# A change to a kernel

A Trainium2 kernel in Tile for eight cores. Each change is traced through the code before it is run; then its result is given, and at the end why.

## The inputs

From the reference program:

~~~python
D_MODEL = 1024
BATCH = 1
SEQ = 1024
DEPTH = 1
GRID_W = 64
CTX_LEN = 256
HEAD_DIM = 64
W_SC = D_MODEL // 4
W_NA = D_MODEL // 2
NA_HEADS = W_NA // HEAD_DIM
W_CF = D_MODEL // 4
D_MIX = W_SC + W_NA + W_CF
SC_K = 3
CF_K = 31
NA_ROWS = 8
NA_COLS = 16
NORM_EPS = 1e-6
LN_EPS = 1e-5
PROJ_SIZES = [W_SC] * 4 + [W_NA] * 4 + [W_CF] * 3
PROJ_SPLITS = [int(s) for s in np.cumsum(PROJ_SIZES)[:-1]]
D_PROJ = int(sum(PROJ_SIZES))
kernel_name = "hybrid_conv_natten_conformer_dit"
_first_inputs = setup_float32
_narrow_inputs = setup_float32
_drawn_inputs = setup_float32
def setup_float32(seed: int = 0) -> dict:
    key = jax.random.key(0)
    ks = jax.random.split(key, 16)
    f32 = jnp.float32
    nrm = lambda k, shape, s: (jax.random.normal(k, shape, f32) * s).astype(f32)
    return {
        "x": nrm(ks[0], (BATCH, SEQ, D_MODEL), 1.0),
        "c": nrm(ks[1], (BATCH, D_MODEL), 1.0),
        "ctx": nrm(ks[2], (BATCH, CTX_LEN, D_MODEL), 1.0),
        "c_ctx": nrm(ks[3], (D_MODEL,), 1.0),
        "norm_g": 1.0 + nrm(ks[4], (DEPTH, D_MODEL), 0.02),
        "w_ada": nrm(ks[5], (DEPTH, D_MODEL, 3 * D_MODEL), 0.5 * D_MODEL ** -0.5),
        "b_ada": nrm(ks[6], (DEPTH, 3 * D_MODEL), 0.02),
        "w_in": nrm(ks[7], (DEPTH, D_MODEL, D_PROJ), D_MODEL ** -0.5),
        "conv_sc": nrm(ks[8], (DEPTH, SC_K, W_SC), SC_K ** -0.5),
        "rpb": nrm(ks[9], (DEPTH, NA_HEADS, 2 * NA_ROWS - 1, 2 * NA_COLS - 1), 0.1),
        "conv_cf": nrm(ks[10], (DEPTH, CF_K, W_CF), CF_K ** -0.5),
        "conv_cf_b": nrm(ks[11], (DEPTH, W_CF), 0.02),
        "ln_cf_g": 1.0 + nrm(ks[12], (DEPTH, W_CF), 0.02),
        "ln_cf_b": nrm(ks[13], (DEPTH, W_CF), 0.02),
        "w_out": nrm(ks[14], (DEPTH, D_MIX, D_MODEL), D_MIX ** -0.5),
        "final_g": 1.0 + nrm(ks[15], (D_MODEL,), 0.02),
    }
def setup_float32(seed=0):
    import zlib
    import numpy as np
    out = dict(_first_inputs(seed))
    spreads = {}
    factors = {'ctx': 14.622,
     'norm_g': 8.0,
     'b_ada': 4.896,
     'rpb': 200.0,
     'conv_cf_b': 200.0,
     'ln_cf_g': 200.0,
     'ln_cf_b': 200.0,
     'final_g': 24.03,
     'c_ctx': 3.816,
     'conv_cf': 5.678}
    for name, (base, spread) in spreads.items():
        noise = np.random.default_rng([zlib.crc32(name.encode()), seed]).standard_normal(out[name].shape)
        drawn = base * np.exp(spread * noise) if base else spread * noise
        out[name] = __import__('jax').numpy.asarray(drawn.astype(out[name].dtype))
    for name, factor in factors.items():
        out[name] = (out[name] * factor).astype(out[name].dtype)
    return out
def setup_float32(seed=0):
    out = dict(_narrow_inputs(seed))
    wider = {'rpb': 12.0, 'ln_cf_g': 12.0, 'ln_cf_b': 10.6, 'final_g': 3.26}
    for name, times in wider.items():
        mean = out[name].mean()
        out[name] = (mean + times * (out[name] - mean)).astype(out[name].dtype)
    return out
def setup_float32(seed=0):
    import zlib
    import numpy as np
    out = dict(_drawn_inputs(seed))
    spreads = {}
    factors = {'ctx': 8.0, 'c_ctx': 8.0}
    for name, (base, spread) in spreads.items():
        noise = np.random.default_rng([zlib.crc32(name.encode()), seed]).standard_normal(out[name].shape)
        drawn = base * np.exp(spread * noise) if base else spread * noise
        out[name] = __import__('jax').numpy.asarray(drawn.astype(out[name].dtype))
    for name, factor in factors.items():
        out[name] = (out[name] * factor).astype(out[name].dtype)
    return out
def setup_inputs():
    return {k: jnp.asarray(v).astype(jnp.bfloat16) for k, v in setup_float32(0).items()}
~~~

## The kernel

This version passes the check below.

~~~python
import numpy as np
import concourse.bass as bass
from concourse import mybir
from concourse.masks import make_identity
from concourse.replica_groups import get_cc_xor_peer_info
BF = mybir.dt.bfloat16
FH = mybir.dt.float16
F32 = mybir.dt.float32
ACT = mybir.ActivationFunctionType
ALU = mybir.AluOpType
AX = mybir.AxisListType
ET = mybir.EngineType
G8 = [list(range(8))]
MESH = ("core_a", "core_b", "hbm")
NEG = -1.0e30
HS = 16.0
PAIRS = [
    (0, 0, 8, 7), (4, 0, 10, None), (8, 4, 10, None), (12, 8, 8, 3),
    (1, 0, 8, 6), (5, 1, 10, None), (9, 5, 10, None), (13, 8, 8, 2),
]
PADL = 64
ARMS = 512
def input_shard_spec():
    return {
        "x": (None, MESH, None),
        "ctx": (None, MESH, None),
        "w_ada": (None, None, MESH),
        "b_ada": (None, MESH),
        "rpb": (None, MESH, None, None),
        "conv_sc": (None, None, MESH),
        "conv_cf": (None, None, MESH),
        "conv_cf_b": (None, MESH),
    }
def _consts():
    c = np.zeros((128, 128 + 32 + 64 + 64), np.float32)
    for s in range(4):
        c[32 * s : 32 * s + 32, 32 * s : 32 * s + 32] = 1.0 / 256
        c[32 * s : 32 * s + 32, 128:160] = np.eye(32)
    for qc in range(64):
        cs = min(max(qc - 8, 0), 48)
        for a in range(2):
            c[64 * a + 63 - qc, 160 + cs : 160 + cs + 16] = 1.0
    c[:, 224:288] = (1.0 - c[:, 160:224]) * NEG
    return c
def kernel(tc, ins, outs):
    import ml_dtypes
    nc = tc.nc
    x, ctx, w_in, w_out = ins["x"][0], ins["ctx"][0], ins["w_in"][0], ins["w_out"][0]
    cst = nc.inline_tensor(_consts().astype(ml_dtypes.bfloat16), name="kconst")
    rpd = nc.dram_tensor("rpb_pad", [PADL + 465 + 111], BF)
    sb_cm = tc.sbuf_pool(name="sb", bufs=1)
    wk_cm = tc.sbuf_pool(name="wk", bufs=2)
    ps_cm = tc.psum_pool(name="ps", bufs=1)
    sched = tc.manual_schedule(engines={ET.PE, ET.DVE, ET.Activation, ET.Pool, ET.SP})
    with sb_cm as sb, wk_cm as wk, ps_cm as ps:
        sched.__enter__()
        def S_tile(name):
            return ps.tile([128, 1024], F32, name=name, tag="S", bufs=1)
        def PT_tile(name, shape, dt):
            return ps.tile(shape, dt, name=name, tag="PT", bufs=2)
        def Z_tile(name, shape, dt=F32):
            return ps.tile(shape, dt, name=name, tag="Z", bufs=2)
        def O_tile(name, shape, dt=F32):
            return ps.tile(shape, dt, name=name, tag="O", bufs=2)
        def T(name, shape, dt=F32):
            return sb.tile(shape, dt, name=name)
        dma = nc.sync.dma_start
        xb = T("xb", [128, 1024], BF)
        dma(out=xb[:], in_=x[:, :])
        ba = T("ba", [1, 384], BF)
        nc.scalar.dma_start(out=ba[:], in_=ins["b_ada"][:, :])
        ngr = T("ngr", [8, 128], BF)
        nc.scalar.dma_start(out=ngr[:], in_=ins["norm_g"][0].rearrange("(k p) -> k p", p=128))
        wa = T("wa", [128, 8, 384], BF)
        wav = ins["w_ada"][0].rearrange("(p k) n -> p k n", k=8)
        dma(out=wa[:, 0:4], in_=wav[:, 0:4, :])
        cc8 = T("cc8", [128, 2, 8], BF)
        dma(out=cc8[:, 0], in_=ins["c"][0].rearrange("(p k) -> p k", k=8))
        dma(out=cc8[:, 1], in_=ins["c_ctx"].rearrange("(p k) -> p k", k=8))
        dma(out=wa[:, 4:8], in_=wav[:, 4:8, :])
        pid = nc.sync.partition_id()
        wv = w_in.rearrange("(k p) n -> p k n", p=128)
        wna = T("wna", [128, 8, 4, 64], BF)
        wcf = T("wcf", [128, 8, 3, 32], BF)
        wsc = T("wsc", [128, 8, 4, 32], BF)
        off64, off32 = pid * 64, pid * 32
        def load_na(j, c0):
            dma(out=wna[:, :, j], in_=wv[:, :, c0 : c0 + 512][:, :, bass.ds(off64, 64)])
        def load_cf(j):
            dma(out=wcf[:, :, j], in_=wv[:, :, 3072 + 256 * j : 3328 + 256 * j][:, :, bass.ds(off32, 32)])
        def load_sc(j):
            dma(out=wsc[:, :, j], in_=wv[:, :, 256 * j : 256 * j + 256][:, :, bass.ds(off32, 32)])
        load_na(2, 1536)
        load_na(3, 2048)
        cb = T("cb", [32, 1024], BF)
        dma(out=cb[:], in_=ctx[:, :])
        zr = T("zr", [1, 128], BF)
        nc.vector.memset(zr[:], 0.0)
        warm = T("warm", [1, 2])
        nc.vector.memset(warm[:], 0.0)
        nc.scalar.activation(warm[:], warm[:], ACT.Tanh)
        idh = T("idh", [128, 128], FH)
        make_identity(nc, idh[:])
        mhalf = T("mhalf", [128, 4])
        nc.gpsimd.memset(mhalf[:], -0.5)
        twos = T("twos", [1, 2], BF)
        nc.gpsimd.memset(twos[:], 2.0)
        idf = T("idf", [32, 32])
        nc.gpsimd.tensor_copy(idf[:], idh[0:32, 0:32])
        identb = T("identb", [128, 128], BF)
        nc.gpsimd.tensor_copy(identb[:], idh[:])
        ident = identb[:]
        ecf = T("ecf", [128, 40])
        esc = T("esc", [128, 16])
        ucf = T("ucf", [128, 264], BF)
        usc = T("usc", [128, 258], BF)
        for t in (ecf, esc, ucf, usc):
            nc.vector.memset(t[:], 0.0)
        tb = T("tb", [128, 21, 64], BF)
        ti = T("ti", [128, 14, 64], BF)
        te = {b: T(f"te{b}", [128, 12, 64], BF) for b in (3, 6)}
        for t in (tb[:, 0:4], tb[:, 17:21], ti[:, 10:14], te[3][:, 8:12], te[6][:, 8:12]):
            nc.vector.memset(t, 0.0)
        kt = T("kt", [128, 1280], FH)
        qt = T("qt", [128, 2, 8, 64], FH)
        CH = ((0, 1), (1, 2), (3, 2), (5, 3))
        hot = Z_tile("hot", [128, 512])
        def warm_pe(n):
            for _ in range(n):
                nc.tensor.matmul(hot[:, 0:256], lhsT=ident, rhs=ucf[:, 0:256], start=True, stop=True)
        warm_pe(15)
        xts = [T(f"xt{h}", [128, n, 128], FH) for h, (_, n) in enumerate(CH)]
        xes = [T(f"xe{h}", [128, 8, n, 128], FH) for h, (_, n) in enumerate(CH)]
        me = T("me", [128, 8, 3, 2])
        xec = T("xec", [128, 8, 8, 32], FH)
        gx_cm = tc.collective(replica_groups=G8, shared_outs=[t[:] for t in xes] + [me[:], xec[:]], sems=6, alternate_barrier_sems=True)
        gx = gx_cm.__enter__()
        ss = T("ss", [128, 2])
        junk = T("junk", [128, 1024])
        nc.vector.scalar_tensor_tensor(
            junk[:, 512:1024], xb[:, 512:1024], 1.0 / 1024, xb[:, 512:1024], op0=ALU.mult, op1=ALU.mult,
            accum_out=ss[:, 1:2],
        )
        nc.scalar.activation(junk[:, 0:512], xb[:, 0:512], ACT.Square, scale=1.0 / 32, accum_out=ss[:, 0:1])
        ms = T("ms", [128, 1])
        nc.vector.tensor_scalar(ms[:], ss[:, 0:1], ss[:, 1:2], 1e-6, op0=ALU.add, op1=ALU.add)
        rstd = T("rstd", [128, 1])
        nc.gpsimd.tensor_tensor(rstd[:], ms[:], mhalf[:, 0:1], op=ALU.pow)
        tcc = T("tcc", [128, 16])
        c16 = cc8[:].rearrange("p i k -> p (i k)")
        nc.scalar.activation(tcc[:], c16, ACT.Tanh, scale=0.5)
        cs = T("cs", [128, 2, 8], BF)
        nc.vector.scalar_tensor_tensor(cs[:].rearrange("p i k -> p (i k)"), tcc[:], 1.0, c16, op0=ALU.add, op1=ALU.mult)
        ssc = T("ssc", [32, 1])
        junk2 = T("junk2", [32, 1024])
        xn = T("xn", [128, 1024], FH)
        txs = []
        nc.vector.tensor_scalar(xn[:, 0:512], xb[:, 0:512], rstd[:], None, op0=ALU.mult)
        nc.scalar.mul(xn[:, 512:1024], xb[:, 512:1024], rstd[:])
        rps = O_tile("rps", [128, 8], BF)
        nc.tensor.transpose(rps[:], ngr[:, :], ident[0:8, 0:8])
        ng = T("ng", [128, 8])
        nc.vector.tensor_scalar(ng[:], rps[:], 1.0 / HS, None, op0=ALU.mult)
        mps = S_tile("mps")
        mps2 = Z_tile("mps2", [128, 512])
        mout = [mps[:, 0:2], mps[:, 512:514], mps2[:, 0:2]]
        def mod_mm(k0, k1):
            for k in range(k0, k1):
                for j in range(3):
                    nc.tensor.matmul(
                        mout[j], lhsT=wa[:, k, 128 * j : 128 * j + 128], rhs=cs[:, :, k], start=k == 0, stop=False
                    )
        m = T("m", [128, 3, 2])
        mod_mm(0, 4)
        for h, (k0, n) in enumerate(CH):
            txs.append((PT_tile, O_tile)[h % 2](f"tx{h}", [128, n, 128], FH))
            for k in range(n):
                nc.tensor.transpose(txs[h][:, k], xn[:, 128 * (k0 + k) : 128 * (k0 + k) + 128], idh[:])
            (nc.scalar.copy if h % 2 else nc.vector.tensor_copy)(xts[h][:], txs[h][:])
            if h == 1:
                mod_mm(4, 8)
                for j in range(3):
                    nc.tensor.matmul(mout[j], lhsT=ba[:, 128 * j : 128 * j + 128], rhs=twos[:], start=False, stop=True)
                for j in range(3):
                    nc.vector.tensor_scalar(m[:, j], mout[j], 0.5, None, op0=ALU.mult)
        nc.vector.tensor_copy(wna[:, 0, 0:2, 0:1], m[:, 0:1].rearrange("p a b -> p b a"))
        load_na(1, 1024)
        load_na(0, 2560)
        rpo = rpd[:].rearrange("(o n) -> o n", o=1)
        dma(out=rpo[:, 0:PADL], in_=zr[:, 0:PADL])
        dma(out=rpo[:, PADL + 465 :], in_=zr[:, 0:111])
        dma(out=rpo[:, PADL : PADL + 465], in_=ins["rpb"][0].rearrange("h a b -> h (a b)"))
        cvr = T("cvr", [36, 32], BF)
        dma(out=cvr[0:31, :], in_=ins["conv_cf"][0])
        dma(out=cvr[31:34, :], in_=ins["conv_sc"][0])
        dma(out=cvr[34:35, :], in_=ins["conv_cf_b"][:, :])
        lnr = T("lnr", [16, 32], BF)
        dma(out=lnr[0:8, :], in_=ins["ln_cf_g"][0].rearrange("(r c) -> r c", c=32))
        dma(out=lnr[8:16, :], in_=ins["ln_cf_b"][0].rearrange("(r c) -> r c", c=32))
        load_cf(1)
        load_cf(0)
        kc = T("kc", [128, 288], BF)
        dma(out=kc[:], in_=cst[:, :])
        bones, dm, m01, mneg = kc[:, 0:128], kc[:, 128:160], kc[:, 160:224], kc[:, 224:288]
        traw = T("traw", [128, 13, 64], BF)
        for a in range(2):
            off = rpd[:].offset + PADL + 15 - 63 + 31 * (2 - 2 * a)
            dma(
                out=traw[64 * a : 64 * a + 64],
                in_=bass.AP(tensor=rpd[:].tensor, offset=off, ap=[[1, 64], [31, 13], [1, 64]]),
            )
        load_cf(2)
        for j in (2, 0, 3, 1):
            load_sc(j)
        nc.scalar.activation(junk2[:], cb[:], ACT.Square, scale=1.0 / 32, accum_out=ssc[:])
        rstc = T("rstc", [32, 1])
        cn = T("cn", [32, 1024], FH)
        tcx = PT_tile("tcx", [128, 8, 32], FH)
        xtc = T("xtc", [128, 8, 32], FH)
        def send(h):
            gx.remote_dma_broadcast_einops(xes[h][:], xts[h][:], remote_sem=gx.sems[h], repeat="R p k t -> S p R k t")
        send(0)
        gx.remote_dma_broadcast_einops(me[:], m[:], remote_sem=gx.sems[5], repeat="R p j i -> S p R j i")
        send(1)
        warm_pe(14)
        gx.wait_inc(gx.sems[0], 16, acquire=[xes[0][:]])
        gx.wait_inc(gx.sems[5], 16, acquire=[me[:]])
        mev = me[:].rearrange("p r j i -> p (r j) i")
        av = T("av", [128, 8, 2])
        nc.vector.scalar_tensor_tensor(
            av[:], mev[:, 8:16], 1.0, ng[:].unsqueeze(2).broadcast_to([128, 8, 2]), op0=ALU.add, op1=ALU.mult
        )
        shv = T("shv", [128, 8, 2])
        nc.vector.tensor_scalar(shv[:], mev[:, 0:8], 1.0 / HS, None, op0=ALU.mult)
        ht = T("ht", [128, 8, 1024], FH)
        hc = T("hc", [128, 8, 256], FH)
        kvp = S_tile("kvp")
        gqp = [PT_tile(f"gqp{n}", [128, 512], F32) for n in range(2)]
        wkv = lambda k: wna[:, k, 2:4].rearrange("p a b -> p (a b)")
        wgq = lambda k: wna[:, k, 0:2].rearrange("p a b -> p (a b)")
        CK = [(h, k) for h, (_, n) in enumerate(CH) for k in range(n)]
        def mod_x(k):
            nc.vector.tensor_scalar(
                ht[:, k].rearrange("p (r t) -> p r t", r=8), xes[CK[k][0]][:, :, CK[k][1]],
                av[:, k, 0:1], shv[:, k, 0:1], op0=ALU.mult, op1=ALU.add,
            )
        def mod_c(k):
            o, i = hc[:, k].rearrange("p (r t) -> p r t", r=8), xec[:, :, k]
            if k % 2:
                nc.scalar.activation(o, i, ACT.Identity, bias=shv[:, k, 1:2], scale=av[:, k, 1:2])
            else:
                nc.vector.tensor_scalar(o, i, av[:, k, 1:2], shv[:, k, 1:2], op0=ALU.mult, op1=ALU.add)
        def proj(out, w, k):
            for n in range(2):
                nc.tensor.matmul(
                    out[n], lhsT=w(k), rhs=ht[:, k, 512 * n : 512 * n + 512],
                    start=k == 0, stop=k == 7,
                )
        kvs = [kvp[:, 0:512], kvp[:, 512:1024]]
        def wait_x(h):
            gx.wait_inc(gx.sems[h], 16, acquire=[xes[h][:]])
        def kv(k):
            mod_x(k)
            proj(kvs, wkv, k)
        def gq(k):
            proj([g[:] for g in gqp], wgq, k)
        kv(0)
        nc.vector.tensor_scalar(ssc[:], ssc[:], 1e-6, None, op0=ALU.add)
        nc.gpsimd.tensor_tensor(rstc[:], ssc[:], mhalf[0:32, 0:1], op=ALU.pow)
        send(2)
        send(3)
        wait_x(1)
        kv(1)
        kv(2)
        gcol = T("gcol", [128, 8], FH)
        nc.vector.tensor_copy(gcol[:], mev[:, 16:24, 0])
        nc.vector.tensor_scalar(cn[:], cb[:], rstc[:], None, op0=ALU.mult)
        gps = [Z_tile("gps0", [128, 512]), Z_tile("gps1", [128, 512])]
        gbc = T("gbc", [128, 1024], BF)
        for k in range(8):
            nc.tensor.matmul(
                gps[k // 4][:, 128 * (k % 4) : 128 * (k % 4) + 128],
                lhsT=gcol[:, k : k + 1].broadcast_to([128, 128]), rhs=idh[:], start=True, stop=True,
            )
        for n in range(2):
            nc.scalar.copy(gbc[:, 512 * n : 512 * n + 512], gps[n][:])
        for k in range(8):
            nc.tensor.transpose(tcx[:, k], cn[:, 128 * k : 128 * k + 128], idh[0:32, 0:32])
        nc.vector.tensor_copy(xtc[:], tcx[:])
        gx.remote_dma_broadcast_einops(xec[:], xtc[:], remote_sem=gx.sems[4], repeat="R p k t -> S p R k t")
        for k in range(3):
            gq(k)
        wait_x(2)
        for k in range(3, 5):
            kv(k)
            gq(k)
        cvp = O_tile("cvp", [32, 64], BF)
        nc.tensor.transpose(cvp[:, 0:35], cvr[0:35, :], ident[0:35, 0:35])
        nc.tensor.transpose(cvp[:, 48:64], lnr[:], ident[0:16, 0:16])
        cvs = T("cvs", [32, 64])
        nc.scalar.copy(cvs[:, 0:35], cvp[:, 0:35])
        nc.scalar.copy(cvs[:, 48:64], cvp[:, 48:64])
        lns = cvs[:, 48:64]
        wait_x(3)
        for k in range(5, 8):
            kv(k)
        gx.wait_inc(gx.sems[4], 16, acquire=[xec[:]])
        gx_cm.__exit__(None, None, None)
        nc.gpsimd.memset(kt[64:128, :], 0.0)
        nc.gpsimd.memset(qt[64:128], 0.0)
        pairf = T("pairf", [128, 128])
        for n in range(2):
            nc.gpsimd.tensor_tensor(pairf[:, 64 * n : 64 * n + 64], idh[:, 0:64], idh[:, 64:128], op=ALU.add)
        for k in range(8):
            mod_c(k)
        cfb = T("cfb", [128, 1])
        lngb = T("lngb", [128, 16])
        for k in range(5, 8):
            gq(k)
        ckv = O_tile("ckv", [128, 256])
        for k in range(8):
            nc.tensor.matmul(ckv[:], lhsT=wkv(k), rhs=hc[:, k], start=k == 0, stop=k == 7)
        wo = T("wo", [128, 8, 1024], BF)
        nc.gpsimd.tensor_copy(wo[:, 0:8:2, 0:1], xec[:, 0, 0:4, 0:1])
        for j0, r0 in ((6, 768), (4, 0), (0, 256), (2, 512)):
            dma(out=wo[:, j0 : j0 + 2], in_=w_out[r0 : r0 + 256, :].rearrange("(j p) n -> p j n", p=128))
        fgb = T("fgb", [128, 512], BF)
        for n in range(2):
            dma(
                out=fgb[64 * n : 64 * n + 64],
                in_=ins["final_g"][512 * n : 512 * n + 512].rearrange("(o n) -> o n", o=1).broadcast_to([64, 512]),
            )
        def scale_wo(eng, j):
            eng.tensor_tensor(wo[:, j], wo[:, j], gbc[:], op=ALU.mult)
        vt = T("vt", [64, 1280], BF)
        tg = T("tg", [64, 1024])
        g2 = T("g2", [64, 1024])
        for s in range(4):
            q = slice(32 * s, 32 * s + 32)
            nc.vector.tensor_scalar(ecf[q, 4 - s : 35 - s], cvs[:, 0:31], 0.5 * HS, None, op0=ALU.mult)
        nc.vector.tensor_scalar(kt[0:64, 0:1024], kvp[0:64, :], HS / 4, None, op0=ALU.mult)
        nc.scalar.mul(vt[:, 0:1024], kvp[64:128, :], HS)
        for n, eng in ((0, nc.vector.tensor_scalar), (1, None)):
            o = qt[0:64, :, 4 * n : 4 * n + 4]
            i = gqp[n][64:128, :].rearrange("p (s h c) -> p h s c", h=2, c=64)[:, :, :, ::-1]
            if n:
                nc.scalar.mul(o, i, HS / 2)
            else:
                nc.vector.tensor_scalar(o, i, HS / 2, None, op0=ALU.mult)
        for n in range(2):
            nc.scalar.activation(tg[:, 512 * n : 512 * n + 512], gqp[n][0:64, :], ACT.Tanh, scale=0.5 * HS)
        nc.vector.tensor_scalar(kt[0:64, 1024:1280], ckv[0:64, :], HS / 4, None, op0=ALU.mult)
        nc.scalar.mul(vt[:, 1024:1280], ckv[64:128, :], HS)
        nc.vector.tensor_tensor(tb[:, 4:17], traw[:], m01.unsqueeze(1).broadcast_to([128, 13, 64]), op=ALU.mult)
        nc.vector.tensor_tensor(tb[:, 4:17], tb[:, 4:17], mneg.unsqueeze(1).broadcast_to([128, 13, 64]), op=ALU.add)
        wcv = T("wcv", [128, 9, 4, 32], BF)
        wcs = T("wcs", [128, 3, 4, 32], BF)
        for mm in range(4):
            i0 = 4 * (-4) - mm + 15 + 4
            nc.gpsimd.tensor_tensor(
                wcv[:, :, mm], dm.unsqueeze(1).broadcast_to([128, 9, 32]),
                ecf[:, i0 : i0 + 33 : 4].unsqueeze(2).broadcast_to([128, 9, 32]), op=ALU.mult,
            )
        nc.gpsimd.tensor_copy(ti[:, 0:10], tb[:, 5:15])
        nc.gpsimd.memset(ti[0:64, 8:10], NEG)
        nc.gpsimd.memset(ti[64:128, 0:2], NEG)
        for s in range(4):
            q = slice(32 * s, 32 * s + 32)
            nc.gpsimd.tensor_copy(cfb[q, :], cvs[:, 34:35])
        for s in range(4):
            q = slice(32 * s, 32 * s + 32)
            nc.gpsimd.tensor_scalar(esc[q, 6 - s : 9 - s], cvs[:, 31:34], 0.5 * HS, None, op0=ALU.mult)
            nc.gpsimd.tensor_copy(lngb[q, :], lns)
        for b in (3, 6):
            nc.gpsimd.tensor_copy(te[b][:, 0:8], tb[:, b + 2 : b + 10])
        for mm in range(4):
            i1 = 4 * (-1) - mm + 1 + 6
            nc.gpsimd.tensor_tensor(
                wcs[:, :, mm], dm.unsqueeze(1).broadcast_to([128, 3, 32]),
                esc[:, i1 : i1 + 9 : 4].unsqueeze(2).broadcast_to([128, 3, 32]), op=ALU.mult,
            )
        va = T("va", [128, 10, 64], BF)
        vo = T("vo", [128, 7, 64], BF)
        def v_transposes():
            vps = O_tile("vps", [128, 10, 64], BF)
            for b in range(10):
                nc.tensor.transpose(vps[:, b], vt[:, 128 * b : 128 * b + 128], ident[0:64, 0:64])
            nc.vector.tensor_copy(va[:], vps[:])
        def v_transposes_odd():
            vps = O_tile("vpo", [128, 7, 64], BF)
            for b in range(7):
                nc.tensor.transpose(vps[:, b], vt[:, 128 * b + 64 : 128 * b + 192], ident[0:64, 0:64])
            nc.scalar.copy(vo[:], vps[:])
        def phase_proj(out, w, k):
            hv = ht[:, k].rearrange("p (t s) -> p s t", s=4)
            for s in range(4):
                nc.tensor.matmul(
                    out[32 * s : 32 * s + 32, :], lhsT=w[:, k], rhs=hv[:, s],
                    start=k == 0, stop=k == 7, tile_position=(0, 32 * s),
                )
        def phase_all(out, w):
            for k in range(8):
                phase_proj(out, w, k)
        yms = [T(f"ym{h}", [64, 8, 64], BF) for h in range(2)]
        g2v = g2[:].rearrange("p (s h c) -> p h s c", h=2, c=64)
        st = {}
        def A1(p):
            r1, us, nr, base = PAIRS[p]
            nw = nr * 64
            W = nw + 256
            sp = S_tile(f"s{p}")
            h, s0 = r1 % 2, r1 // 2
            ql = qt[:, h, s0 : s0 + 2].rearrange("p a c -> p (a c)")
            kw, kx = kt[:, 64 * us : 64 * us + nw], kt[:, 1024:1280]
            parts = [(0, kx), (256, kw)] if base == 2 else [(0, kw), (nw, kx)]
            for c0, rhs in parts:
                n0, n1 = 0, rhs.shape[1]
                while n0 < n1:
                    n = min(n1 - n0, 512 - (c0 + n0) % 512)
                    nc.tensor.matmul(sp[:, c0 + n0 : c0 + n0 + n], lhsT=ql, rhs=rhs[:, n0 : n0 + n], start=True, stop=True)
                    n0 += n
            bias = {None: ti[:], 7: tb[:, 9:21], 2: tb[:, 0:12]}.get(base, te.get(base, ti)[:])
            st[p] = dict(sp=sp, W=W, bias=bias.rearrange("p a b -> p (a b)"))
        def A2(p):
            sp, W = st[p]["sp"], st[p]["W"]
            nm = wk.tile([128, 1], F32, name="nm")
            sx = wk.tile([128, 896], F32, name="sx")
            nc.vector.tensor_tensor_reduce(
                sx[:, 0:W], sp[:, 0:W], st[p]["bias"], scale=-1.0, scalar=3.0e38, op0=ALU.add, op1=ALU.min, accum_out=nm[:]
            )
            st[p].update(nm=nm, sx=sx)
        def A3(p):
            nm, sx, W = st[p]["nm"], st[p]["sx"], st[p]["W"]
            pb = wk.tile([128, 896], BF, name="pb", bufs=3)
            sm = wk.tile([128, 1], F32, name="sm", bufs=3)
            nc.scalar.activation(pb[:, 0:W], sx[:, 0:W], ACT.Exp, bias=nm[:], scale=-1.0, accum_out=sm[:])
            st[p].update(pb=pb, sm=sm)
        def A(p):
            A1(p)
            A2(p)
            A3(p)
        def B(p):
            pb, nb = st[p]["pb"], st[p]["W"] // 128
            pp = PT_tile(f"pp{p}", [128, 7, 128], BF)
            pt = wk.tile([128, 7, 128], BF, name="pt")
            for b in range(nb):
                nc.tensor.transpose(pp[:, b], pb[:, 128 * b : 128 * b + 128], ident)
            (nc.vector.tensor_copy if p == 6 else nc.scalar.copy)(pt[:, 0:nb], pp[:, 0:nb])
            st[p]["pt"] = pt
        def C(p):
            r1, us, nr, base = PAIRS[p]
            pt = st[p]["pt"]
            vals = [(vo if us % 2 else va)[:, us // 2 + b] for b in range(nr // 2)]
            vctx = [va[:, 8], va[:, 9]]
            vals = vctx + vals if base == 2 else vals + vctx
            op = O_tile(f"o{p}", [128, 512])
            for b, v in enumerate(vals):
                nc.tensor.matmul(op[:, 0:64], lhsT=pt[:, b], rhs=v, start=b == 0, stop=b == len(vals) - 1)
            rs = wk.tile([128, 1], F32, name="rs")
            nc.vector.reciprocal(rs[:], st[p]["sm"][:])
            yn = wk.tile([128, 64], BF, name="yn")
            nc.vector.tensor_scalar(yn[:], op[:, 0:64], rs[:], 0.5 * HS, op0=ALU.mult, op1=ALU.mult)
            st[p]["yn"] = yn
        def D(p):
            h, s0 = PAIRS[p][0] % 2, PAIRS[p][0] // 2
            yt = O_tile(f"yt{p}", [64, 2, 64], BF)
            nc.tensor.transpose(yt[:].rearrange("p a c -> p (a c)"), st[p]["yn"][:], ident)
            nc.vector.tensor_tensor(yms[h][:, s0 : s0 + 2], yt[:, :, ::-1], g2v[:, h, s0 : s0 + 2], op=ALU.mult)
        zq = Z_tile("zq", [128, 256])
        phase_all(zq[:], wcf[:, :, 1])
        tq = T("tq", [128, 256])
        nc.scalar.activation(tq[:], zq[:], ACT.Tanh, scale=0.5 * HS)
        A(0)
        nc.vector.scalar_tensor_tensor(
            g2[:, 0:512], tg[:, 0:512], 1.0, gqp[0][0:64, :], op0=ALU.add, op1=ALU.mult
        )
        zp = Z_tile("zp", [128, 256])
        phase_all(zp[:], wcf[:, :, 0])
        nc.vector.scalar_tensor_tensor(ucf[:, 4:260], tq[:], 1.0, zp[:], op0=ALU.add, op1=ALU.mult)
        v_transposes()
        v_transposes_odd()
        nc.vector.scalar_tensor_tensor(
            g2[:, 512:1024], tg[:, 512:1024], 1.0, gqp[1][0:64, :], op0=ALU.add, op1=ALU.mult
        )
        A1(1)
        zg = Z_tile("zg", [128, 256])
        phase_all(zg[:], wcf[:, :, 2])
        tgc = T("tgc", [128, 256])
        nc.scalar.activation(tgc[:], zg[:], ACT.Tanh, scale=0.5 * HS)
        A2(1)
        A3(1)
        ug = T("ug", [128, 8, 2, 32], BF)
        uge = T("uge", [128, 8, 2, 32], BF)
        B(0)
        A(2)
        zcf = Z_tile("zcf", [128, 256])
        for o in range(9):
            nc.tensor.matmul(
                zcf[:], lhsT=wcv[:, o].rearrange("p a b -> p (a b)"), rhs=ucf[:, o : o + 256],
                start=o == 0, stop=o == 8,
            )
        nc.vector.scalar_tensor_tensor(
            ug[:, :, 1], tgc[:].rearrange("p (r t) -> p r t", r=8), 1.0,
            zg[:].rearrange("p (r t) -> p r t", r=8), op0=ALU.add, op1=ALU.mult,
        )
        nc.vector.tensor_scalar(
            ug[:, :, 0], zcf[:].rearrange("p (r t) -> p r t", r=8), cfb[:], None, op0=ALU.add
        )
        scale_wo(nc.gpsimd, 4)
        scale_wo(nc.gpsimd, 5)
        scale_wo(nc.gpsimd, 0)
        scale_wo(nc.gpsimd, 1)
        with tc.collective(replica_groups=G8, shared_outs=[uge[:]], sems=1) as cc:
            (s0,) = cc.sems
            cc.remote_dma_broadcast_einops(uge[:], ug[:], remote_sem=s0, rearrange="R p S j t -> S p R j t")
            cc.wait_inc(s0, 16, acquire=[uge[:]])
        U, GG = uge[:, :, 0], uge[:, :, 1]
        def bc8(t):
            return t.unsqueeze(1).broadcast_to([128, 8, 32])
        def relay(dst, src, t, scale):
            t = t.rearrange("p (j t s) -> p j t s", j=2, s=4)
            for s in range(4):
                for i in range(4):
                    nc.tensor.matmul(
                        t[32 * i : 32 * i + 32, :, :, s], lhsT=ident[:, 32 * s : 32 * s + 32], rhs=src[:, i : i + 5 : 4],
                        start=True, stop=True, tile_position=(0, 32 * i),
                    )
            nc.scalar.mul(dst, t.rearrange("p j t s -> p (j t s)"), scale)
        C(0)
        B(1)
        A(3)
        D(0)
        zc = Z_tile("zc", [128, 256])
        phase_all(zc[:], wsc[:, :, 2])
        csb = T("csb", [128, 256])
        nc.scalar.mul(csb[:], zc[:], HS)
        scale_wo(nc.vector, 6)
        C(1)
        B(2)
        mu = O_tile("mu", [128, 32])
        for r in range(8):
            nc.tensor.matmul(mu[:], lhsT=bones, rhs=U[:, r], start=r == 0, stop=r == 7)
        uc = T("uc", [128, 8, 32])
        nc.vector.tensor_tensor(uc[:], U, bc8(mu[:]), op=ALU.subtract)
        sq = T("sq", [128, 8, 32], BF)
        nc.scalar.activation(sq[:], uc[:], ACT.Square)
        A(4)
        D(1)
        zh = Z_tile("zh", [128, 256])
        phase_all(zh[:], wsc[:, :, 0])
        C(2)
        B(3)
        nc.vector.tensor_tensor(usc[:, 1:257], csb[:], zh[:], op=ALU.mult)
        var = O_tile("var", [32, 4])
        for r in range(8):
            nc.tensor.matmul(var[:], lhsT=sq[:, r], rhs=kc[:, 0:128:32], start=r == 0, stop=r == 7)
        ve = T("ve", [32, 4])
        nc.vector.tensor_scalar(ve[:], var[:], 1e-5, None, op0=ALU.add)
        lr = T("lr", [32, 4])
        nc.gpsimd.tensor_tensor(lr[:], ve[:], mhalf[0:32, 0:4], op=ALU.pow)
        lrx = T("lrx", [32, 4, 32])
        nc.gpsimd.tensor_copy(lrx[:], lr[:].unsqueeze(2).broadcast_to([32, 4, 32]))
        A1(5)
        scale_wo(nc.vector, 7)
        A2(5)
        A3(5)
        D(2)
        zgs = Z_tile("zgs", [128, 256])
        phase_all(zgs[:], wsc[:, :, 3])
        tgs = T("tgs", [128, 256])
        nc.scalar.activation(tgs[:], zgs[:], ACT.Tanh, scale=0.5 * HS)
        C(3)
        lrb = O_tile("lrb", [128, 32])
        nc.tensor.matmul(lrb[:], lhsT=lrx[:].rearrange("p a b -> p (a b)"), rhs=idf[:], start=True, stop=True)
        un = T("un", [128, 8, 32])
        nc.vector.tensor_tensor(un[:], uc[:], bc8(lrb[:]), op=ALU.mult)
        bg = T("bg", [128, 256])
        nc.vector.scalar_tensor_tensor(bg[:], tgs[:], 1.0, zgs[:], op0=ALU.add, op1=ALU.mult)
        nc.gpsimd.tensor_tensor(un[:], un[:], lngb[:, 0:8].unsqueeze(2).broadcast_to([128, 8, 32]), op=ALU.mult)
        nc.gpsimd.tensor_tensor(un[:], un[:], lngb[:, 8:16].unsqueeze(2).broadcast_to([128, 8, 32]), op=ALU.add)
        unq = T("unq", [128, 8, 32])
        nc.gpsimd.tensor_tensor(unq[:], un[:], GG, op=ALU.mult)
        B(4)
        D(3)
        A1(6)
        tn = T("tn", [128, 8, 32])
        nc.scalar.activation(tn[:], un[:], ACT.Tanh, scale=0.5)
        A2(6)
        A3(6)
        yzs = [T(f"yz{h}", [128, 8, 64], BF) for h in range(2)]
        with tc.collective(replica_groups=G8, shared_outs=[yzs[0][0:64]], sems=1) as cc:
            (s0,) = cc.sems
            cc.remote_dma_broadcast_einops(yzs[0][0:64], yms[0][:], remote_sem=s0, rearrange="R p S t -> S p R t")
            cc.wait_inc(s0, 16, acquire=[yzs[0][0:64]])
        scale_wo(nc.gpsimd, 2)
        scale_wo(nc.gpsimd, 3)
        zb = Z_tile("zb", [128, 256])
        phase_all(zb[:], wsc[:, :, 1])
        C(4)
        A1(7)
        A2(7)
        B(5)
        A3(7)
        yse = T("yse", [128, 8, 32], BF)
        ysc = T("ysc", [128, 8, 32], BF)
        ycf = T("ycf", [128, 8, 32], BF)
        ycx = T("ycx", [128, 2, 128], BF)
        ysx = T("ysx", [128, 2, 128], BF)
        ops = [None, None]
        def oresid(h):
            ops[h] = Z_tile(f"ops{h}", [128, 512])[:]
            for n in range(2):
                nc.tensor.matmul(
                    ops[h][64 * n : 64 * n + 64, :], lhsT=ident[:, 64 * h : 64 * h + 64],
                    rhs=xb[:, 512 * n : 512 * n + 512], start=True, stop=False, tile_position=(0, 64 * n),
                )
        def oproj(h, j, lhsT, stop=False):
            for n in range(2):
                nc.tensor.matmul(
                    ops[h][64 * n : 64 * n + 64, :], lhsT=lhsT, rhs=wo[:, j, 512 * n : 512 * n + 512],
                    start=False, stop=stop, tile_position=(0, 64 * n),
                )
        def ona(h, j0, j1, stop=False):
            for j in range(j0, j1):
                oproj(h, j, yzs[h][:, 2 * j], stop=stop and j == j1 - 1)
        def ocf(h, stop=False):
            for j in range(2):
                oproj(h, 6 + j, ycx[:, j, 64 * h : 64 * h + 64], stop=stop and j == 1)
        def osc(h, stop=False):
            for j in range(2):
                oproj(h, 4 + j, ysx[:, j, 64 * h : 64 * h + 64], stop=stop and j == 1)
        fss = [T(f"fs{h}", [128, 4]) for h in range(2)]
        rfs = [T(f"rf{h}", [128, 512]) for h in range(2)]
        oes = [T(f"oe{h}", [128, 8, 512], BF) for h in range(2)]
        obs = [t[:, 0] for t in oes]
        def norm1(h):
            fs = fss[h]
            nc.scalar.activation(junk[:, 0:512], ops[h], ACT.Square, scale=1.0 / 32, accum_out=fs[:, 0:1])
        def norm2(h):
            fs = fss[h]
            tot = O_tile(f"tot{h}", [128, 1])
            nc.tensor.matmul(tot[:], lhsT=pairf[:], rhs=fs[:, 0:1], start=True, stop=True)
            nc.vector.tensor_scalar(fs[:, 1:2], tot[:], 1e-6, None, op0=ALU.add)
            nc.vector.tensor_tensor(rfs[h][:], ops[h], fgb[:], op=ALU.mult)
            nc.gpsimd.tensor_tensor(fs[:, 2:3], fs[:, 1:2], mhalf[:, 0:1], op=ALU.pow)
        def norm3(h):
            nc.vector.tensor_scalar(obs[h], rfs[h][:], fss[h][:, 2:3], None, op0=ALU.mult)
        yo = outs[0][0].rearrange("(r h t) d -> t h r d", h=2, t=64)
        def gather(cc, h):
            sems = cc.sems[3 * h : 3 * h + 3]
            for arm in tc.SwitchCoreId([ET.Pool, ET.SP] + [ET.Activation] * h, n=ARMS):
                rank = arm.logical % 8
                peers = [
                    get_cc_xor_peer_info(arm.logical ^ rank ^ r, r, node_id_4=arm.node_id_4) if r else None
                    for r in range(8)
                ]
                def store(r0, r1, n):
                    (nc.scalar if h * n else nc.sync).dma_start(
                        out=yo[:, h, r0:r1, 512 * n : 512 * n + 512], in_=oes[h][64 * n : 64 * n + 64, r0:r1]
                    )
                if rank == 0:
                    if h == 0:
                        cc.wait_entry_barrier(synchronizes=[oes[0][:, 1:8], oes[1][:, 1:8]])
                    for n in range(2):
                        store(0, 1, n)
                    incs = [bin(v.peer_dma_mask).count("1") if v else 0 for v in peers]
                    cc.wait_inc(sems[2], sum(incs[1:4]), acquire=[oes[h][:, 1:4]])
                    for n in range(2):
                        store(1, 4, n)
                    for n in range(2):
                        cc.wait_inc(sems[n], sum(incs[4:8]), acquire=[oes[h][64 * n : 64 * n + 64, 4:8]])
                        store(4, 8, n)
                else:
                    to = peers[rank]
                    for n in range(2) if rank >= 4 else (2,):
                        q = slice(64 * n, 64 * n + 64) if n < 2 else slice(0, 128)
                        cc.remote_dma(
                            oes[h][q, rank], oes[h][q, 0], remote_sem=sems[n],
                            pid=to.peer_pid, routing_id=to.peer_routing_id, dma_engine_mask=to.peer_dma_mask,
                        )
        bg2 = T("bg2", [128, 256])
        nc.vector.scalar_tensor_tensor(bg2[:], bg[:], HS * HS, zb[:], op0=ALU.mult, op1=ALU.mult)
        zcv = Z_tile("zcv", [128, 256])
        for o in range(3):
            nc.tensor.matmul(
                zcv[:], lhsT=wcs[:, o].rearrange("p a b -> p (a b)"), rhs=usc[:, o : o + 256], start=o == 0, stop=o == 2
            )
        B(6)
        C(5)
        nc.vector.tensor_tensor(ysc[:].rearrange("p r t -> p (r t)"), bg2[:], zcv[:], op=ALU.mult)
        with tc.collective(replica_groups=G8, shared_outs=[yzs[1][0:64], yse[:]], sems=2) as cc:
            cc.remote_dma_broadcast_einops(yse[:], ysc[:], remote_sem=cc.sems[1], rearrange="R p S t -> S p R t")
            cc.wait_inc(cc.sems[1], 16, acquire=[yse[:]])
            nc.scalar.copy(yzs[0][64:128, 0:8:2], yzs[0][0:64, 1:8:2])
            oresid(0)
            D(4)
            B(7)
            nc.vector.scalar_tensor_tensor(ycf[:], tn[:], 1.0, unq[:], op0=ALU.add, op1=ALU.mult)
            C(6)
            D(5)
            relay(ycx[:].rearrange("p j t -> p (j t)"), ycf, PT_tile("rcf", [128, 256], F32)[:], 0.25 * HS)
            ona(0, 0, 2)
            C(7)
            D(6)
            relay(ysx[:].rearrange("p j t -> p (j t)"), yse, PT_tile("rsc", [128, 256], F32)[:], 1.0)
            D(7)
            cc.remote_dma_broadcast_einops(yzs[1][0:64], yms[1][:], remote_sem=cc.sems[0], rearrange="R p S t -> S p R t")
            cc.wait_inc(cc.sems[0], 16, acquire=[yzs[1][0:64]])
        ocf(0)
        ona(0, 2, 4)
        osc(0, True)
        norm1(0)
        oresid(1)
        nc.vector.tensor_copy(yzs[1][64:128, 0:8:2], yzs[1][0:64, 1:8:2])
        ocf(1)
        with tc.collective(
            replica_groups=G8, shared_outs=[oes[0][:, 1:8], oes[1][:, 1:8]], sems=6, alternate_barrier_sems=True
        ) as cc:
            norm2(0)
            osc(1)
            norm3(0)
            gather(cc, 0)
            ona(1, 0, 4, True)
            norm1(1)
            norm2(1)
            norm3(1)
            gather(cc, 1)
        sched.__exit__(None, None, None)
~~~

## The check

Each version is built for the chip and then run in the instruction-level simulator with its race detector on. The run must end, and the outputs must be finite and agree with the reference within bounds. A version can fail by a data race, a semaphore race, a deadlock, NaN or inf, wrong values, a read of memory that it has not written, or a refusal by the build. The simulator fills memory that was never written with NaN and refuses most reads of bytes that still belong to an earlier tile. Tile gives a tile its slot at its first write; tiles of one tag take their slots in the order in which the code first writes them, while other ready work may be reordered; a deadlock over slots is found when the kernel is built. The race detector takes semaphore waits and drains, with what follows from them, as order. Queue order serves between TensorE's matmuls and transposes, except in the row-tile case below; on another engine it does not order a compute instruction's write after an earlier compute instruction's read, whatever the distance. It also counts as data races, when nothing orders them, two engines on one PSUM bank and 32-partition quadrant, reads included; two matmuls from different row tiles of one tiling mode into one bank and quadrant; and two Pool instructions in which different Q7 cores both read or both write the same 16 partitions, the cores being counted from each operand's start partition. A wait on an engine's compute instruction covers its earlier compute instructions. Most reads of SBUF or PSUM bytes last written under another tensor's name are refused, padding included.

## Change 1, to the kernel above

~~~diff
--- before.py
+++ after.py
@@ -67,10 +67,6 @@
         dma = nc.sync.dma_start
         xb = T("xb", [128, 1024], BF)
         dma(out=xb[:], in_=x[:, :])
-        ba = T("ba", [1, 384], BF)
-        nc.scalar.dma_start(out=ba[:], in_=ins["b_ada"][:, :])
-        ngr = T("ngr", [8, 128], BF)
-        nc.scalar.dma_start(out=ngr[:], in_=ins["norm_g"][0].rearrange("(k p) -> k p", p=128))
         wa = T("wa", [128, 8, 384], BF)
         wav = ins["w_ada"][0].rearrange("(p k) n -> p k n", k=8)
         dma(out=wa[:, 0:4], in_=wav[:, 0:4, :])
@@ -78,26 +74,28 @@
         dma(out=cc8[:, 0], in_=ins["c"][0].rearrange("(p k) -> p k", k=8))
         dma(out=cc8[:, 1], in_=ins["c_ctx"].rearrange("(p k) -> p k", k=8))
         dma(out=wa[:, 4:8], in_=wav[:, 4:8, :])
-        pid = nc.sync.partition_id()
         wv = w_in.rearrange("(k p) n -> p k n", p=128)
         wna = T("wna", [128, 8, 4, 64], BF)
         wcf = T("wcf", [128, 8, 3, 32], BF)
         wsc = T("wsc", [128, 8, 4, 32], BF)
+        ba = T("ba", [1, 384], BF)
+        dma(out=ba[:], in_=ins["b_ada"][:, :])
+        ngr = T("ngr", [8, 128], BF)
+        dma(out=ngr[:], in_=ins["norm_g"][0].rearrange("(k p) -> k p", p=128))
+        pid = nc.sync.partition_id()
         off64, off32 = pid * 64, pid * 32
-        def load_na(j, c0):
+        def load_na(j, c0, dma=dma, off64=off64):
             dma(out=wna[:, :, j], in_=wv[:, :, c0 : c0 + 512][:, :, bass.ds(off64, 64)])
         def load_cf(j):
             dma(out=wcf[:, :, j], in_=wv[:, :, 3072 + 256 * j : 3328 + 256 * j][:, :, bass.ds(off32, 32)])
         def load_sc(j):
             dma(out=wsc[:, :, j], in_=wv[:, :, 256 * j : 256 * j + 256][:, :, bass.ds(off32, 32)])
-        load_na(2, 1536)
-        load_na(3, 2048)
         cb = T("cb", [32, 1024], BF)
-        dma(out=cb[:], in_=ctx[:, :])
         zr = T("zr", [1, 128], BF)
         nc.vector.memset(zr[:], 0.0)
         warm = T("warm", [1, 2])
         nc.vector.memset(warm[:], 0.0)
+        pid_act = nc.scalar.partition_id()
         nc.scalar.activation(warm[:], warm[:], ACT.Tanh)
         idh = T("idh", [128, 128], FH)
         make_identity(nc, idh[:])
@@ -123,6 +121,10 @@
             nc.vector.memset(t, 0.0)
         kt = T("kt", [128, 1280], FH)
         qt = T("qt", [128, 2, 8, 64], FH)
+        nc.vector.memset(kt[64:128, :], 0.0)
+        nc.vector.memset(wna[:, 0, 2:4, 0:1], 0.0)
+        load_na(2, 1536, nc.scalar.dma_start, pid_act * 64)
+        load_na(3, 2048, nc.scalar.dma_start, pid_act * 64)
         CH = ((0, 1), (1, 2), (3, 2), (5, 3))
         hot = Z_tile("hot", [128, 512])
         def warm_pe(n):
@@ -186,6 +188,7 @@
         nc.vector.tensor_copy(wna[:, 0, 0:2, 0:1], m[:, 0:1].rearrange("p a b -> p b a"))
         load_na(1, 1024)
         load_na(0, 2560)
+        dma(out=cb[:], in_=ctx[:, :])
         rpo = rpd[:].rearrange("(o n) -> o n", o=1)
         dma(out=rpo[:, 0:PADL], in_=zr[:, 0:PADL])
         dma(out=rpo[:, PADL + 465 :], in_=zr[:, 0:111])
@@ -215,7 +218,7 @@
         nc.scalar.activation(junk2[:], cb[:], ACT.Square, scale=1.0 / 32, accum_out=ssc[:])
         rstc = T("rstc", [32, 1])
         cn = T("cn", [32, 1024], FH)
-        tcx = PT_tile("tcx", [128, 8, 32], FH)
+        tcx = O_tile("tcx", [128, 8, 32], FH)
         xtc = T("xtc", [128, 8, 32], FH)
         def send(h):
             gx.remote_dma_broadcast_einops(xes[h][:], xts[h][:], remote_sem=gx.sems[h], repeat="R p k t -> S p R k t")
@@ -265,15 +268,15 @@
         def gq(k):
             proj([g[:] for g in gqp], wgq, k)
         kv(0)
-        nc.vector.tensor_scalar(ssc[:], ssc[:], 1e-6, None, op0=ALU.add)
-        nc.gpsimd.tensor_tensor(rstc[:], ssc[:], mhalf[0:32, 0:1], op=ALU.pow)
+        wait_x(1)
         send(2)
         send(3)
-        wait_x(1)
         kv(1)
         kv(2)
         gcol = T("gcol", [128, 8], FH)
         nc.vector.tensor_copy(gcol[:], mev[:, 16:24, 0])
+        nc.vector.tensor_scalar(ssc[:], ssc[:], 1e-6, None, op0=ALU.add)
+        nc.gpsimd.tensor_tensor(rstc[:], ssc[:], mhalf[0:32, 0:1], op=ALU.pow)
         nc.vector.tensor_scalar(cn[:], cb[:], rstc[:], None, op0=ALU.mult)
         gps = [Z_tile("gps0", [128, 512]), Z_tile("gps1", [128, 512])]
         gbc = T("gbc", [128, 1024], BF)
@@ -284,15 +287,17 @@
             )
         for n in range(2):
             nc.scalar.copy(gbc[:, 512 * n : 512 * n + 512], gps[n][:])
+        for k in range(3):
+            gq(k)
         for k in range(8):
             nc.tensor.transpose(tcx[:, k], cn[:, 128 * k : 128 * k + 128], idh[0:32, 0:32])
+        wait_x(2)
+        mod_x(3)
+        mod_x(4)
         nc.vector.tensor_copy(xtc[:], tcx[:])
         gx.remote_dma_broadcast_einops(xec[:], xtc[:], remote_sem=gx.sems[4], repeat="R p k t -> S p R k t")
-        for k in range(3):
-            gq(k)
-        wait_x(2)
         for k in range(3, 5):
-            kv(k)
+            proj(kvs, wkv, k)
             gq(k)
         cvp = O_tile("cvp", [32, 64], BF)
         nc.tensor.transpose(cvp[:, 0:35], cvr[0:35, :], ident[0:35, 0:35])
@@ -306,7 +311,6 @@
             kv(k)
         gx.wait_inc(gx.sems[4], 16, acquire=[xec[:]])
         gx_cm.__exit__(None, None, None)
-        nc.gpsimd.memset(kt[64:128, :], 0.0)
         nc.gpsimd.memset(qt[64:128], 0.0)
         pairf = T("pairf", [128, 128])
         for n in range(2):
@@ -361,9 +365,6 @@
                 wcv[:, :, mm], dm.unsqueeze(1).broadcast_to([128, 9, 32]),
                 ecf[:, i0 : i0 + 33 : 4].unsqueeze(2).broadcast_to([128, 9, 32]), op=ALU.mult,
             )
-        nc.gpsimd.tensor_copy(ti[:, 0:10], tb[:, 5:15])
-        nc.gpsimd.memset(ti[0:64, 8:10], NEG)
-        nc.gpsimd.memset(ti[64:128, 0:2], NEG)
         for s in range(4):
             q = slice(32 * s, 32 * s + 32)
             nc.gpsimd.tensor_copy(cfb[q, :], cvs[:, 34:35])
@@ -371,6 +372,9 @@
             q = slice(32 * s, 32 * s + 32)
             nc.gpsimd.tensor_scalar(esc[q, 6 - s : 9 - s], cvs[:, 31:34], 0.5 * HS, None, op0=ALU.mult)
             nc.gpsimd.tensor_copy(lngb[q, :], lns)
+        nc.gpsimd.tensor_copy(ti[:, 0:10], tb[:, 5:15])
+        nc.gpsimd.memset(ti[0:64, 8:10], NEG)
+        nc.gpsimd.memset(ti[64:128, 0:2], NEG)
         for b in (3, 6):
             nc.gpsimd.tensor_copy(te[b][:, 0:8], tb[:, b + 2 : b + 10])
         for mm in range(4):
~~~

### Trace

1. The diff, in order.
 - `ba` and `ngr` DMAs move from the ACT queue to `nc.sync`, after the second `wa` load.
 - `load_na` takes `dma` and `off64` as defaults; `pid` is created later.
 - `load_na(2)` and `load_na(3)` move to `nc.scalar.dma_start` with `pid_act * 64`.
 - `cb` DMA moves behind `load_na(0, 2560)`.
 - `kt[64:128]` memset moves from Pool to DVE, early; a new DVE memset touches `wna[:, 0, 2:4, 0:1]`.
 - `tcx` changes tag from PT to O.
 - `wait_x(1)` goes ahead of `send(2)`, `send(3)`; the `ssc`/`rstc` lines go after `gcol`.
 - `gq(0..2)` goes before the `tcx` transposes; `wait_x(2)`, `mod_x(3)`, `mod_x(4)` go before the `xtc` copy and its broadcast.
 - The three `ti` instructions on Pool move after the `cfb`, `esc`, `lngb` loops.

2. Names and registers. `off64` is assigned before `def load_na`, so the default binds. `load_cf` and `load_sc` use the outer `dma` and `off32`, still on SP with the SP register. The two ACT calls pass an offset from `nc.scalar.partition_id()`, so register and issuing engine agree. The slice is 512 columns and the offset reaches 7*64 = 448, plus 64 = 512: inside. ACT issue is hardware DGE, with no cast, since `wna` and `w_in` are both bf16.

3. Does the memset of `wna` overwrite loaded weights? It writes `wna[:, 0, 2:4, 0:1]`, shape [128,2,1], and is coded before the two DMAs that rewrite `wna[:, :, 2]` and `wna[:, :, 3]`. Tile sees a write after a write, and the DMAs wait for DVE. The later DVE copy touches indices 0:2 of that axis, which do not overlap. All 64 columns of slots 2 and 3 come from the DMA before `wkv` reads them.

4. `ba` and `ngr`. First reads: `rps` transposes `ngr`; the third term of `mout` reads `ba`. Both DMAs sit on SP ahead of anything that waits on `m`, the first gated DMA being `load_na(1)` behind `wna[:, 0, 0:2, 0:1]`. No cycle.

5. `cb` now follows `load_na(1)` and `load_na(0)`, which wait for the DVE copy of `m`. ACT reaches `Square` of `cb` after the `xts[1]` and `xts[3]` copies. Could ACT stall something that `cb` needs? `m` needs `tcc` (ACT, earlier), `mod_mm` and the `xts` copies, all earlier in ACT order. After the stall ACT owes only `gbc` copies and later work. The chain ends.

6. `kt`. Readers take 128 partitions: `kt[:, 64*us : ...]` and `kt[:, 1024:1280]`. Rows 64..127 come from the early DVE memset over all 1280 columns; rows 0..63 from `kvp` (1024 columns) and `ckv` (256). Complete. `qt[64:128]` keeps its Pool memset. The removed Pool instruction carried no wait that another line depends on by bytes.

7. Slots for PT, two of them. First writes before: tx0, tx2, tcx, gqp0, gqp1. Now: tx0, tx2, gqp0, gqp1, with `gq(0)` writing both. gqp0 takes tx0's bank after the DVE copy `xts[0]`, gqp1 takes tx2's after `xts[2]`. Next is pp0, needing a gqp release: gqp0 is last read by the first `g2` line, gqp1 by the second, both coded before `B(0)`. Closed.

8. Slots for O: rps, tx1, tx3, tcx, cvp, ckv, vps. rps holds slot 0 until `ng`; tx1 slot 1; tx3 slot 0 after `ng`; tcx slot 1 after the `xts[1]` copy on ACT; cvp slot 0 after the `xts[3]` copy; ckv slot 1 after the `xtc` copy. Is there a cycle: PE at `ckv` waiting for DVE's `xtc` copy, which follows `mod_x(4)`? `mod_x(4)` needs `xes[2]` and nothing from later PE work. Each tile is at most one bank: tcx is 8*32*2 = 512 bytes. The PSUM total stays 2+2+2+2 = 8 banks. PE writes cvp in one bank while DVE reads tcx in the other, so no collision.

9. Cross-core order. Sends 0, `me`, 1 precede waits 0, 5. Then `wait_x(1)` needs every peer's send 1, which each core issues before its own wait on 1. Sends 2 and 3 follow, then `wait_x(2)` needs send 2 from peers. The `xec` send comes after `wait_x(2)`, and nothing before wait 4 needs it. Each sem gets one broadcast and one wait of 16: 0, 1, 2, 3, 4, 5 each once. No semaphore gains a second increment.

10. Statistics. `ssc` add on DVE, `rstc` pow on Pool, `cn` on DVE: writer before reader in code, and Pool is past sends 2 and 3 by then. `mhalf[0:32]` was written early. `cn` reads `cb` and `rstc`; transposes read `cn`; `xtc` reads all eight blocks of `tcx`. Could DVE, held at `mod_x(3)` for peers, hold up peers? Their send 2 needs only `xts[2]` and wait 1. Closed.

11. The split projection. For k = 3 and 4, `proj(kvs, wkv, k)` follows both `mod_x`, then `gq(k)`. k runs 0,1,2,3,4,5,6,7 for kv; gq runs 0..2, 3, 4, 5..7; start at 0, stop at 7. `gcol` and `gps` stay in Z, where no first-write order changes: hot, mps2, gps0, gps1, zq.

12. Pool reorder. `ti` copy uses cores 0..7; `ti[64:128, 0:2]` memset counts cores 0..3 from partition 64, so it writes bytes that cores 4..7 wrote. Is that ordered? It is an overlapping write to one tile, a dependency Tile tracks, and the trio stays in the same internal order. New neighbours: wcv then `cfb`, and the `ti` memset then the `te` copy. `cfb[32:64]` is written by cores 0 and 1, and the same partitions of wcv by cores 2 and 3; the `ti[64:128]` memset writes partitions 64..127 from cores 0..3, the `te` copies from cores 4..7; the bytes are apart in both pairs, but different cores write the same 16 partitions, so each pair still needs an order. `wcs` reads `esc` after more instructions than before; that cross-core read is a tracked dependency. `ti` is first read by `A2(1)`, coded later.

13. Forecast. No capacity change, no new semaphore use, no unwritten read. The riskiest new accesses are the ACT-queue loads over the memset bytes, closed by the overlap on `wna[:, 0, 2:4, 0:1]`, and `tcx` in O, closed by the `xts[1]` copy and by the `xtc` copy before `ckv`. The remaining doubt is Pool's cross-core order around the moved trio. A pass is expected.

Verdict before the run: it passes the check (chance of passing: 85 in 100).

### Result

The version passed the check.

## Why change 1 passed

A near version deadlocked:

~~~text
concourse.bass_interp.DeadlockException: Deadlock detected!
Tile tcx_295 (needed by I-361, InstMatmult from kernel.py::293) is waiting for a slot of tag 'PT' of pool 'ps' (bufs=2); all of that tag's slots are held by gqp0_323, gqp1_324.
If the tiles on a line above must be live at the same time, raise bufs= for their tag or give some of them another tag.
Core 0, ins I-362, InstMatmult from kernel.py::293 deadlocked waiting for instruction I-361, InstMatmult from kernel.py::293 to start in instruction I-362
Core 0, ins I-363, InstMatmult from kernel.py::293 deadlocked waiting for instruction I-362, InstMatmult from kernel.py::293 to start in instruction I-363
[cut]
~~~

From that version to this one:

~~~diff
--- before.py
+++ after.py
@@ -219,5 +219,5 @@
         rstc = T("rstc", [32, 1])
         cn = T("cn", [32, 1024], FH)
-        tcx = PT_tile("tcx", [128, 8, 32], FH)
+        tcx = O_tile("tcx", [128, 8, 32], FH)
         xtc = T("xtc", [128, 8, 32], FH)
         def send(h):
~~~

The riskiest move is `gq(k)` for `range(3)` going ahead of the `tcx` transposes. Tag PT has two slots, and a tile gets its slot at its first write, so `gq(0)` now fills PT with `gqp0` and `gqp1`, after `tx0` and `tx2`. These two stay live until `g2`, `tg` and `qt` have read them, which needs `gq(7)`, coded behind the transposes on TensorE.

The near version still had `tcx = PT_tile(...)`. Its message says so: `tcx_295`, needed by I-361, waits for a slot of tag 'PT' held by `gqp0_323` and `gqp1_324`; I-362 and I-363 then wait behind it. The holders cannot be released before matmuls queued behind the transposes, a cycle that the build reports.

`tcx = O_tile(...)` keeps it right. O's first writes run `rps`, `tx1`, `tx3`, `tcx`, `cvp`, `ckv`; `tcx` takes `tx1`'s slot after the `xts[1]` copy, and `ckv` takes it back after the `xtc` copy. No release there needs later TensorE work.

In the kernel before the change the transposes stood ahead of `gq(0)`, so PT went to `tx0`, `tx2`, `tcx`, `gqp0`, `gqp1`, and `gqp1` followed `tcx` after the `xtc` copy. The rule comes from the check's slot statement and the message.

On a chip. No chip run of this version is shown, and a pass in the simulator leaves that open.

The trace in hindsight. The forecast was right. Steps 7 and 8 decided it: they listed PT and O in first-write order and found each release.

Step 10 is false in "Their send 2 needs only `xts[2]` and wait 1": `wait_x(1)` executes nothing and holds no engine, so send 2 does not need that wait. Step 11 is false in "`gcol` and `gps` stay in Z": `gcol` comes from `T(...)`, the `sb` pool; only `gps0` and `gps1` are in Z. Step 5 is false in "mod_mm and the `xts` copies, all earlier in ACT order": `mod_mm` runs on TensorE, the `xts[0]` and `xts[2]` copies run on DVE, and `m` reads no `xts` tile. Step 12's list of new neighbours leaves out the last `lngb` copy followed by the `ti` copy. None of these changes the verdict.

Step 10's "Pool is past sends 2 and 3 by then" rests on a guess, since the engine that issues the sends is not printed. The pass settles the doubt about the moved `ti` trio for the simulator only.

To carry over. When the first write of long-lived tiles moves ahead of another tile of the same tag, list that tag's first writes in the new order and check that no holder's release needs work queued behind the waiting instruction on its own engine.
